# A change to a kernel

A Trainium2 kernel in Tile for eight cores. Each change is traced through the code before it is run; then its result is given, and at the end why.

## The inputs

From the reference program:

~~~python
D_MODEL = 2048
BATCH = 1
SEQ = 256
DEPTH = 1
MIX_WIDTH = D_MODEL
GDN_WIDTH = MIX_WIDTH // 2
POOL_WIDTH = MIX_WIDTH - GDN_WIDTH
GDN_HEAD_DIM = 128
GDN_HEADS = GDN_WIDTH // GDN_HEAD_DIM
CONV_K = 4
CHUNK = 64
POOL_WINDOWS = (2, 4, 8, 16)
POOL_GROUPS = len(POOL_WINDOWS)
POOL_GROUP_DIM = POOL_WIDTH // POOL_GROUPS
MEM_LEN = 256
XATTN_HEADS = 4
XATTN_HEAD_DIM = D_MODEL // XATTN_HEADS
D_FF = 4 * D_MODEL
IN_COLS = 4 * GDN_WIDTH + 2 * GDN_HEADS + POOL_WIDTH
DEEPNORM_ALPHA = (2.0 * DEPTH) ** 0.25
DEEPNORM_BETA = (8.0 * DEPTH) ** -0.25
LN_EPS = 1e-5
NORM_EPS = 1e-6
kernel_name = "hybrid_gdn_pool_deepnorm_layer"
~~~

The reference program's inputs, by name, type and shape, before any split over the cores:

~~~text
x: bfloat16 [1, 256, 2048]
mem: bfloat16 [1, 256, 2048]
w_in: bfloat16 [1, 2048, 5136]
conv_w: bfloat16 [1, 4, 3072]
a_log: bfloat16 [1, 8]
dt_bias: bfloat16 [1, 8]
gdn_norm_w: bfloat16 [1, 128]
pool_w: bfloat16 [1, 4, 256, 256]
pool_scale: bfloat16 [1, 1024]
w_out: bfloat16 [1, 2048, 2048]
ln1_g: bfloat16 [1, 2048]
ln1_b: bfloat16 [1, 2048]
xq_w: bfloat16 [1, 2048, 2048]
xk_w: bfloat16 [1, 2048, 2048]
xv_w: bfloat16 [1, 2048, 2048]
xo_w: bfloat16 [1, 2048, 2048]
ln2_g: bfloat16 [1, 2048]
ln2_b: bfloat16 [1, 2048]
w_up: bfloat16 [1, 2048, 8192]
w_down: bfloat16 [1, 8192, 2048]
ln3_g: bfloat16 [1, 2048]
ln3_b: bfloat16 [1, 2048]
~~~

## The kernel

This version passes the check below. Parts that the changes do not touch are left out, as marked.

~~~python
import math
import numpy as np
import ml_dtypes
import concourse.bass as bass
from concourse import mybir
from concourse.libnrt import PhysicalAddress, get_dma_mask_from_physical, logical_to_physical_core_id
BF = mybir.dt.bfloat16
F32 = mybir.dt.float32
ACT = mybir.ActivationFunctionType
ALU = mybir.AluOpType
AX = mybir.AxisListType
ALPHA = 2.0 ** 0.25
LN_EPS = 1e-5
NORM_EPS = 1e-6
GROUPS = [list(range(8))]
def input_shard_spec():
    a8 = ("core_a", "core_b", "hbm")
    a4 = ("core_a", "core_b")
    return {
        "a_log": (None, a8),
        "dt_bias": (None, a8),
        "pool_w": (None, a4, None, "hbm"),
# ... lines 23 to 33 left out
    }
def _pack(parts, dt):
    offs, cols, o = {}, [], 0
    for k, v in parts.items():
        v = np.asarray(v, np.float32)
        offs[k] = (o, v.shape[1])
        cols.append(v)
        o += v.shape[1]
    return np.concatenate(cols, 1).astype(dt), offs
def _tables():
    i = np.arange(128)
    r, c = i[:, None], i[None, :]
    parts = {"ones": np.ones((128, 128))}
    parts["tri"] = (r <= c)
    parts["low"] = (r > c)
    for s in (1, 2, 4, 8, 16, 32, 64):
        parts[f"mt{s}"] = (r // (2 * s) == c // (2 * s)) & ((c // s) % 2 == 1) & ((r // s) % 2 == 0)
    parts["m1"] = parts["mt1"].T
    parts["mean128"] = np.full((128, 128), 1.0 / 128)
    x = np.arange(240)[None, :]
    parts["shift"] = (x == 112 + r % 16)
# ... lines 55 to 59 left out
    for k, nm in enumerate(("selm", "selv")):
        m = np.zeros((128, 128))
        m[k:16:2] = 1.0 / 2048
        parts[nm] = m
    parts["selc"] = np.stack([parts["selm"][:, 0], parts["selv"][:, 0]], 1)
    tb, offs = _pack(parts, ml_dtypes.bfloat16)
# ... lines 66 to 68 left out
    band = np.zeros((8, 256, 256), np.float32)
# ... lines 70 to 76 left out
        band[k] = m / np.minimum(t[None, :] + 1, win) - np.eye(256)
    return tb, offs, tf, foffs, core, band.astype(ml_dtypes.bfloat16), np.eye(128).astype(ml_dtypes.bfloat16)
def kernel(tc, ins, outs):
    nc = tc.nc
    tb, offs, tf, foffs, core_np, band_np, id_np = _tables()
    tb_d = nc.inline_tensor(tb, name="tbl_bf")
    id_d = nc.inline_tensor(id_np, name="tbl_id")
    tf_d = nc.inline_tensor(tf, name="tbl_f")
    core_d = nc.inline_tensor(core_np, name="tbl_core")
    band_d = nc.inline_tensor(band_np, name="tbl_band")
    pid = nc.sync.partition_id()
    pair = nc.s_assert_within(pid >> 1, 0, 3)
    par = nc.s_assert_within(pid & 1, 0, 1)
    parS = nc.s_assert_within(nc.scalar.partition_id() & 1, 0, 1)
    parV = nc.s_assert_within(nc.vector.partition_id() & 1, 0, 1)
    V, S, G, T = nc.vector, nc.scalar, nc.gpsimd, nc.tensor
    dma, gdma = nc.sync.dma_start, nc.gpsimd.dma_start
    ET = mybir.EngineType
    def copyS(out, in_, scale=1.0):
        return S.activation(out, in_, ACT.Identity, scale=scale)
    def copyV(out, in_):
        return V.tensor_copy(out, in_)
    def mm(out, lhsT, rhs, start=True, stop=True):
        return T.matmul(out, lhsT, rhs, start=start, stop=stop)
    def evac(n, out, in_):
        (copyS if n % 2 else copyV)(out, in_)
    def after(a, b):
        tc.add_manual_dep(a.ins, b.ins.name, mybir.DependencyInfo(mybir.DependencyClass.Sync, mybir.DependencyReason.DATA),
                          reason="bounded DMA queue")
        return a
    paced = []
    def pdma(w, **kw):
        d = dma(**kw)
        if len(paced) >= w:
            after(d, paced[-w])
        paced.append(d)
    def gate(ap):
        G.memset(ap, 0.0)
    units, posts = [], []
    def fill(n):
        while n > 0 and (units or posts):
            due = [q for q in posts if q[0] <= 0 or not units]
            if due:
                posts.remove(due[0])
                due[0][1]()
                continue
            units.pop(0)()
            for q in posts:
                q[0] -= 1
            n -= 1
    def drain():
        while units or posts:
            fill(1)
    def job(fns, post, lag=4):
        last = fns[-1]
        def tail():
            last()
            for n, p in enumerate(post if isinstance(post, list) else [post]):
                posts.append([p[0], p[1]] if isinstance(p, tuple) else [lag + 3 * n, p])
        units.extend(fns[:-1] + [tail])
    with tc.sbuf_pool(name="per", bufs=1) as per, tc.psum_pool(name="psF", bufs=4) as psF, \
            tc.psum_pool(name="psC", bufs=4) as psC, \
            tc.manual_schedule(engines={ET.PE, ET.Activation, ET.DVE, ET.Pool, ET.SP}):
        def bankF(nm):
            return psF.tile([128, 512], F32, name=nm, tag="F")
        def bankC(nm):
            return psC.tile([128, 512], F32, name=nm, tag="C")
        def bankT(nm, f=False):
            return (psF if f else psC).tile([128, 1024], BF, name=nm, tag="F" if f else "C")
        identt = per.tile([128, 128], BF, name="identt")
        tbl = per.tile([128, tb.shape[1]], BF, name="tbl")
        tfl = per.tile([128, tf.shape[1]], F32, name="tfl")
        cor = per.tile([128, 18], F32, name="cor")
        ident = identt[:]
        def cb(k, p=128):
            o, n = offs[k]
            return tbl[0:p, o:o + n]
        def cf(k, p=128):
            o, n = foffs[k]
            return tfl[0:p, o:o + n]
        def bc(ap, n):
            return ap.unsqueeze(1).to_broadcast([128, n, 128])
        scr = per.tile([128, 4], F32, name="scr")
        warmt = per.tile([128, 256], BF, name="warmt")
        V.memset(warmt[:], 0.0)
        V.memset(scr[:], 0.0)
        def warm(n):
            b = bankC("warm")
            for k in range(n):
                mm(b[:, 0:256], warmt[:, 0:128], warmt[:])
# ... lines 167 to 169 left out
        epc = per.tile([128, 4], F32, name="epc")
# ... lines 171 to 173 left out
        E_L2, E_RMS, E_LN, E_ONE = range(4)
        def powr(out, in_, eps, p):
            S.activation(out, in_, ACT.Ln, bias=epc[:, eps:eps + 1])
            S.activation(out, out, ACT.Exp, scale=p)
        wout = per.tile([128, 16, 256], BF, name="wout", tag="w3")
        xo = per.tile([128, 16, 256], BF, name="xo", tag="w2")
        wq = [per.tile([128, 16, 256], BF, name=f"wq{a}", tag=f"w{a}") for a in range(2)]
        Ko = per.tile([128, 2, 256], BF, name="Ko")
        rx = {n: per.tile([128, 256], BF, name="rx_" + n) for n in "kvqz"}
        rx["K"] = per.tile([128, 2, 256], BF, name="rx_K")
        rx["p"] = per.tile([128, 2, 256], BF, name="rx_p")
        rx["b"] = per.tile([128, 4], F32, name="rx_b")
        Va = per.tile([128, 8, 2, 256], BF, name="Va")
        U = per.tile([128, 8, 256], BF, name="U")
        Mg = per.tile([128, 8, 256], BF, name="Mg")
        Mp = per.tile([128, 8, 256], BF, name="Mp")
        H1 = [per.tile([128, 8, 130], BF, name=f"H1{i}") for i in range(2)]
        S1 = per.tile([16, 512], BF, name="S1")
        S2 = per.tile([16, 512], BF, name="S2")
        PT = per.tile([128, 8, 2, 128], BF, name="PT")
        H2 = [per.tile([128, 8, 258], BF, name=f"H2{i}") for i in range(2)]
        res = per.tile([128, 512], BF, name="res")
        rcv = [per.tile([128, 512], BF, name=f"rcv{j}") for j in range(8)]
        FG = [per.tile([128, 4, 256], BF, name=f"FG{j}") for j in range(4)]
        cols = per.tile([128, 128], F32, name="cols")
        xown = per.tile([128, 2, 256], BF, name="xown")
        lnr = per.tile([8, 4, 256], BF, name="lnr")
        shared = [Va, Mg, Mp, S1, S2, PT, res] + H1 + H2 + rcv + FG + list(rx.values())
        cctx = tc.collective(replica_groups=GROUPS, shared_outs=[t[:] for t in shared], sems=len(shared))
        with cctx as cc:
            sem_of = {id(t): cc.sems[n] for n, t in enumerate(shared)}
            def bcast(dst, src, tile_, **pat):
                s = sem_of[id(tile_)]
                inc = cc.remote_dma_broadcast_einops(dst, src, remote_sem=s, **pat)
                cc.wait_inc(s, inc, acquire=[dst])
            def p2p(n, src):
                dst = rx[n]
                s = sem_of[id(dst)]
                for arm in tc.SwitchCoreId([ET.Pool], n=512):
                    to = logical_to_physical_core_id(arm.logical ^ 1, arm.node_id_4, trn_type="TRN2")
                    pa = PhysicalAddress.from_phys(to, node_id=arm.node_id_4)
                    mask = get_dma_mask_from_physical(int(arm) % 128, to)
                    assert pa.rid == arm.pa.rid and mask == 0xFFFF
                    cc.remote_dma(dst[:], src, remote_sem=s, pid=pa.pnc, routing_id=pa.rid, dma_engine_mask=mask)
                cc.wait_inc(s, 16, acquire=[dst[:]])
            early = tc.sbuf_pool(name="early", bufs=1)
            ep = early.__enter__()
            wkt = {n: ep.tile([128, 8, 256], BF, name="w_" + n) for n in "kvqz"}
            wp = ep.tile([128, 8, 256], BF, name="wp")
            xT = ep.tile([128, 8, 256], BF, name="xT")
            xb = ep.tile([128, 2, 1024], BF, name="xb")
            xoN = ep.tile([128, 2, 256], BF, name="xoN")
            memT = ep.tile([128, 16, 256], BF, name="memT")
            xk = ep.tile([128, 16, 256], BF, name="xk")
            xv = ep.tile([128, 16, 256], BF, name="xv")
            wba = ep.tile([128, 8, 16], BF, name="wba")
            rows = ep.tile([128, 128], BF, name="rows")
            rowc = ep.tile([12, 128], BF, name="rowc")
            colc = ep.tile([128, 12], F32, name="colc")
            band = ep.tile([128, 2, 256], BF, name="band")
            pw = ep.tile([128, 2, 128], BF, name="pw")
            win = ins["w_in"][0]
            def wcols(start, n):
                return win[:, bass.ds(start, n)].rearrange("(j p) c -> p j c", p=128)
            def wload(t, nm, w=2):
                pdma(w, out=t, in_=ins[nm][0].rearrange("(j p) c -> p j c", p=128))
            sc1 = per.tile([128, 2], BF, name="sc1")
# ... lines 241 to 263 left out
            yy, pads, pps, sqs, snd, own_ = {}, {}, {}, {}, {}, {}
            def pj(n, w, kt, pool=bankF):
                if kt == 0 and w == 0:
                    pps[n] = pool("pj")
                mm(pps[n][:, w * 256:(w + 1) * 256], wkt[n][:, kt, w * 128:(w + 1) * 128], xT[:, kt, :], kt == 0, kt == 7)
            def send(n):
                snd[n] = ep.tile([128, 256], BF, name="snd_" + n, tag="snd" + str("kvqz".index(n) % 2))
                copyS(snd[n][:], pps[n][:, bass.ds(256 - parS * 256, 256)])
                p2p(n, snd[n][:])
                if n != "k":
                    own_[n] = ep.tile([128, 256], BF, name="own_" + n)
                    copyS(own_[n][:], pps[n][:, bass.ds(parS * 256, 256)])
            def padc(n):
                V.tensor_tensor(pads[n][:, 3:259], pps[n][:, bass.ds(parV * 256, 256)] if n == "k" else own_[n][:], rx[n][:], ALU.add)
            def zadd():
                zsum = ep.tile([128, 256], BF, name="zsum")
                V.tensor_tensor(zsum[:], own_["z"][:], rx["z"][:], ALU.add)
                pps["z"] = zsum
            for n in "kvq":
                pads[n] = ep.tile([128, 259], BF, name="pad_" + n)
# ... lines 284 to 296 left out
            ba = ep.tile([128, 4, 8], F32, name="ba")
            bas = ep.tile([128, 8], F32, name="bas")
# ... lines 299 to 303 left out
            pdma(2, out=tbl[:], in_=tb_d[:, :])
            pdma(2, out=wkt["q"][:], in_=wcols(pair * 256, 256))
            for n, nm in enumerate(("ln2_g", "ln2_b")):
                dma(out=rows[20 + 2 * n:22 + 2 * n, :], in_=ins[nm][0, bass.ds(pid * 256, 256)].rearrange("(a b) -> a b", b=128))
            pdma(2, out=wp[:], in_=wcols(pair * 256 + 4112, 256))
            pdma(2, out=wkt["z"][:], in_=wcols(pair * 256 + 3072, 256))
            pdma(2, out=band[:], in_=band_d[bass.ds(pid, 1), :, :].rearrange("o (h p) c -> p (o h) c", p=128))
            mb = ep.tile([128, 2, 2048], BF, name="mb")
            pdma(2, out=pw[:], in_=ins["pool_w"][0, 0].rearrange("(j p) c -> p j c", p=128))
            for h in range(2):
                pdma(2, out=mb[:, h, :], in_=ins["mem"][0, h * 128:(h + 1) * 128, :])
            def wload2(t, nm):
                for e in range(2):
                    pdma(2, out=t[:, 8 * e:8 * e + 8, :], in_=ins[nm][0, e * 1024:(e + 1) * 1024, :].rearrange("(j p) c -> p j c", p=128))
            wload2(xk, "xk_w")
            pdma(2, out=tfl[:], in_=tf_d[:, :])
            pdma(2, out=xoN[:], in_=ins["x"][0][:, bass.ds(pid * 256, 256)].rearrange("(h p) c -> p h c", p=128))
            wload2(wout, "w_out")
            wload2(xv, "xv_w")
            for a, o in enumerate((par * 256, 256 - par * 256)):
                for e in range(2):
                    pdma(2, out=wq[a][:, 8 * e:8 * e + 8, :], in_=ins["xq_w"][0, e * 1024:(e + 1) * 1024, bass.ds(o, 256)].rearrange("(j p) c -> p j c", p=128))
            for n, nm in enumerate(("ln2_g", "ln2_b", "ln3_g", "ln3_b")):
                pdma(2, out=lnr[:, n, :], in_=ins[nm][0].rearrange("(a b) -> a b", a=8))
            sc1f = ep.tile([128, 2], F32, name="sc1f")
            copyS(sc1f[:], sc1[:])
            def col(n):
                return cols[:, n:n + 1]
            dg = ep.tile([128, 12, 128], BF, name="dg")
            def taps(s, E):
                for j in range(4):
                    E.tensor_scalar(dg[:, 4 * s + j, :], ident, colc[:, 3 * j + s:3 * j + s + 1], None, ALU.mult)
            taps(1, V)
            sc1e = ep.tile([128, 1], F32, name="sc1e")
# ... lines 338 to 341 left out
            spu = ep.tile([128, 6], F32, name="spu")
            V.tensor_scalar(spu[:, 0:2], bav[:, 1, :], sc1f[:, 1:2], None, ALU.add)
            V.scalar_tensor_tensor(spu[:, 2:4], spu[:, 0:2], -1.0, spu[:, 0:2], ALU.mult, ALU.min)
            def cv(n, s, j, pool=bankF):
                if j == 0:
                    pps[n] = pool("pc")
                mm(pps[n][:, 0:256], dg[:, 4 * s + j, :], pads[n][:, j:j + 256], j == 0, j == 3)
            ths = {}
            def silu(n, fin=None):
                def a():
                    ths[n] = ep.tile([128, 256], F32, name="th", tag="th", bufs=2)
                    S.activation(ths[n][:], pps[n][:, 0:256], ACT.Exp, scale=-1.0)
                def b():
                    S.activation(ths[n][:], ths[n][:], ACT.Ln, bias=epc[:, E_ONE:E_ONE + 1])
                def c():
                    yy[n] = ep.tile([128, 256], BF, name="y_" + n)
                    S.activation(ths[n][:], ths[n][:], ACT.Exp, scale=-1.0)
                    V.tensor_tensor(yy[n][:], pps[n][:, 0:256], ths[n][:], ALU.mult)
                    if fin:
                        fin()
                return [a, b, c]
            def square(n):
                sqs[n] = ep.tile([128, 256], BF, name="sq_" + n, tag="sq")
                V.tensor_tensor(sqs[n][:], yy[n][:], yy[n][:], ALU.mult)
            def norm(n, pool):
                ss = pool("ss")
                mm(ss[:, 0:256], cb("ones"), sqs[n][:])
                return ss
            def l2n(n, ss):
                rs = ep.tile([128, 256], F32, name="rs_" + n, tag="rs")
                powr(rs[:], ss[:, 0:256], E_L2, -0.5)
                o = ep.tile([128, 256], BF, name="n_" + n)
                V.tensor_tensor(o[:], yy[n][:], rs[:], ALU.mult)
                return o
            kp, state = {}, {}
            def setq():
                state["qn"] = l2n("q", state["ssq"])
            def ssq():
                state["ssq"] = norm("q", bankF)
            vb = ep.tile([128, 2, 128], BF, name="vb")
            def vtr():
                t = bankT("tr", True)
                for h in range(2):
                    T.transpose(t[:, h * 128:(h + 1) * 128], yy["v"][:, h * 128:(h + 1) * 128], ident)
                state["vt"] = t
            def vbs():
                for h in range(2):
                    V.tensor_scalar(vb[:, h, :], state["vt"][:, h * 128:(h + 1) * 128], beta[:, h:h + 1], None, ALU.mult)
            kdec = ep.tile([128, 128], BF, name="kdec")
            kbe = ep.tile([128, 128], BF, name="kbe")
            def ktr():
                t = bankT("tr", True)
                for h in range(2):
                    T.transpose(t[:, h * 128:(h + 1) * 128], kn[:, h * 128:(h + 1) * 128], ident)
                state["kt"] = t
            def kds():
                V.tensor_scalar(kdec[:], state["kt"][:, 0:128], ex2[:, 128:129], None, ALU.mult)
                V.tensor_scalar(kbe[:], state["kt"][:, 128:256], bes[:], None, ALU.mult)
            aT = ep.tile([128, 2, 128], BF, name="aT")
            qe = ep.tile([128, 128], BF, name="qe")
            def aqm():
                aq = bankF("aqp")
                for h in range(2):
                    hs = slice(h * 128, (h + 1) * 128)
                    mm(aq[:, hs], kn[:, hs], state["qn"][:, hs])
                state["aq"] = aq
            def aqs():
                V.scalar_tensor_tensor(aT[:], state["aq"][:, 0:256].rearrange("p (a b) -> p a b", a=2), sc, MB[:], ALU.mult, ALU.mult)
                V.tensor_tensor(qe[:], state["qn"][:, 128:256], qe_row[:], ALU.mult)
            zz = ep.tile([128, 256], BF, name="zz")
            def zpost():
                V.tensor_scalar(zz[:], yy["z"][:], col(12), None, ALU.mult)
            pt_ = ep.tile([128, 2, 256], BF, name="pt_")
            pld = ep.tile([128, 2, 256], BF, name="pld")
            mx = ep.tile([128, 256], BF, name="mx")
            def ppm(h, kt):
                if kt == 0 and h == 0:
                    state["pp"] = bankF("pp")
                mm(state["pp"][:, h * 256:(h + 1) * 256], xT[:, kt, h * 128:(h + 1) * 128], wp[:, kt, :], kt == 0, kt == 7)
            def psend():
                snd["p"] = ep.tile([128, 512], BF, name="snd_p")
                copyS(snd["p"][:], state["pp"][:])
                p2p("p", snd["p"][:].rearrange("p (a b) -> p a b", a=2))
            def padd():
                V.tensor_tensor(pt_[:].rearrange("p a b -> p (a b)"), snd["p"][:], rx["p"][:].rearrange("p a b -> p (a b)"), ALU.add)
            def xot():
                t = bankT("tr", True)
                for i in range(2):
                    for h in range(2):
                        T.transpose(t[:, i * 256 + h * 128:i * 256 + (h + 1) * 128], xoN[:, h, i * 128:(i + 1) * 128], ident)
                state["xo"] = t
            def xop():
                copyV(xown[:].rearrange("p a b -> p (a b)"), state["xo"][:, 0:512])
            def bandm(ct, h):
                if ct == 0 and h == 0:
                    state["pq"] = bankF("pq")
                mm(state["pq"][:, ct * 256:(ct + 1) * 256], pt_[:, h, ct * 128:(ct + 1) * 128], band[:, h, :], h == 0, h == 1)
            def pwm(ct):
                if ct == 0:
                    state["pm"] = bankF("pm")
                mm(state["pm"][:, 0:256], pw[:, ct, :], pld[:, ct, :], ct == 0, ct == 1)
            def pmpost():
                S.activation(mx[:], state["pm"][:, 0:256], ACT.Identity, scale=col(13))
                bcast(Mp[:], mx[:], Mp, repeat="R p f -> S p R f")
            def mtr(b, h, j):
                if j == 0:
                    state["mt"] = bankT("tr", True)
                for e in range(2):
                    kt = b * 8 + j + e
                    T.transpose(state["mt"][:, (j + e) * 128:(j + e + 1) * 128], mb[:, h, kt * 128:(kt + 1) * 128], ident)
            def mtpost(b, h):
                t = state["mt"]
                return lambda: evac(1, memT[:, b * 8:(b + 1) * 8, h * 128:(h + 1) * 128], t[:].rearrange("p (j c) -> p j c", j=8))
            kvs = ep.tile([128, 2, 256], BF, name="kvs")
            def kvm(w, i, kt):
                if i == 0 and kt == 0:
                    state["pk", w] = bankF("pk")
                mm(state["pk", w][:, i * 256:(i + 1) * 256], (xk, xv)[w][:, kt, i * 128:(i + 1) * 128], memT[:, kt, :], kt == 0, kt == 15)
            def kvpost(w):
                if w == 0:
                    copyS(Ko[:].rearrange("p a b -> p (a b)"), state["pk", w][:])
                    p2p("K", Ko[:])
                    state["Ksent"] = True
                else:
                    copyS(kvs[:].rearrange("p a b -> p (a b)"), state["pk", w][:])
                    bcast(Va[:], kvs[:], Va, repeat="R p a f -> S p R a f")
            def memjob(b, h):
                us = [lambda j=j: mtr(b, h, j) for j in range(0, 8, 2)]
                def post():
                    t = state["mtb"].pop(0)[:].rearrange("p (j c) -> p j c", j=8)
                    for e in range(2):
                        evac(e, memT[:, b * 8 + e * 4:b * 8 + e * 4 + 4, h * 128:(h + 1) * 128], t[:, e * 4:e * 4 + 4])
                last = us[-1]
                def l2():
                    last()
                    state.setdefault("mtb", []).append(state["mt"])
                job(us[:-1] + [l2], post, 2)
            kvu = [[lambda w=w, i=i, kt=kt: kvm(w, i, kt) for i in range(2) for kt in range(16)] for w in range(2)]
            def pjob(n, fin):
                if n == "p":
                    job([lambda h=h, kt=kt: ppm(h, kt) for h in range(2) for kt in range(8)], [(3, psend), (29, padd)])
                    return
                job([lambda w=w, kt=kt: pj(n, w, kt) for w in range(2) for kt in range(8)], [(3, lambda: send(n))] + fin)
            def rtr():
                t = bankT("tr", True)
                T.transpose(t[:, 0:128], rows[:], ident)
                state["rows"] = t
            def rcp():
                copyS(cols[:], state["rows"][:, 0:128])
            beta = ep.tile([128, 2], F32, name="beta")
            nbeta = ep.tile([128, 2], F32, name="nbeta")
            graw = ep.tile([128, 2], F32, name="graw")
# ... lines 494 to 505 left out
            ks[1]()
            fill(8)
            ghl = ep.tile([128, 4], BF, name="ghl")
            copyV(ghl[:, 0:2], graw[:])
            V.tensor_tensor(ghl[:, 2:4], graw[:], ghl[:, 0:2], ALU.subtract)
            gN = ep.tile([128, 4, 128], BF, name="gN", tag="gN")
            V.tensor_tensor(gN[:], bc(cb("low"), 4), ghl[:].unsqueeze(2).to_broadcast([128, 4, 128]), ALU.mult)
# ... lines 513 to 518 left out
            dB = ep.tile([128, 2, 128], BF, name="dB")
# ... lines 520 to 523 left out
            for h in range(2):
                mm(p1[:, h * 128:(h + 1) * 128], gN[:, h, :], cb("tri"), True, False)
                mm(p1[:, h * 128:(h + 1) * 128], gN[:, 2 + h, :], cb("tri"), False, True)
            mm(p1[:, 256:512], cb("ones"), dB[:].rearrange("p a b -> p (a b)"))
            posts.append([30, lambda: padc("v")])
            units.append(rtr)
            posts.append([4, rcp])
            posts.append([16, lambda: taps(2, V)])
            pjob("q", [(26, lambda: padc("q"))])
            pjob("p", None)
            job([lambda j=j: cv("v", 2, j) for j in range(4)], silu("v"))
            pjob("z", [(26, zadd), (30, zs[0]), (33, zs[1]), (36, zs[2])])
            rs = ep.tile([128, 256], F32, name="rs_k", tag="rs")
            S.activation(rs[:], ss[:, 0:256], ACT.Ln, bias=epc[:, E_L2:E_L2 + 1])
            S.activation(rs[:], rs[:], ACT.Exp, scale=-0.5)
            eg = ep.tile([128, 4], F32, name="eg")
            S.activation(eg[:, 0:2], graw[:], ACT.Exp)
            ex1 = ep.tile([128, 2, 128], BF, name="ex1")
            S.activation(ex1[:].rearrange("p a b -> p (a b)"), p1[:, 0:256], ACT.Exp)
            kn = ep.tile([128, 256], BF, name="kn")
            V.tensor_tensor(kn[:], yy["k"][:], rs[:], ALU.mult)
            fill(4)
            KKp = bankC("KKp")
            for h in range(2):
                hs = slice(h * 128, (h + 1) * 128)
                mm(KKp[:, hs], kn[:, hs], kn[:, hs])
            MA = ep.tile([128, 2, 128], BF, name="MA")
            V.tensor_tensor(MA[:].rearrange("p a b -> p (a b)"), ex1[:].rearrange("p a b -> p (a b)"), p1[:, 256:512], ALU.mult)
            V.tensor_tensor(eg[:, 2:4], eg[:, 0:2], nbeta[:], ALU.mult)
            MC = ep.tile([128, 2, 128], BF, name="MC")
            for h in range(2):
                V.tensor_scalar(MC[:, h, :], cb("m1"), eg[:, 2 + h:3 + h], None, ALU.mult)
            XX = ep.tile([128, 2, 2, 128], BF, name="XX0", tag="XX", bufs=2)
            tmpx = ep.tile([128, 2, 2, 128], BF, name="tmpx", tag="gN")
            lv = (2, 4, 8, 16, 32, 64)
            AT = {s: ep.tile([128, 2, 128], BF, name=f"AT{s}") for s in lv}
            def mkat(s):
                V.tensor_tensor(AT[s][:], LT[:], bc(cb(f"mt{s}"), 2), ALU.mult)
            LT = ep.tile([128, 2, 128], BF, name="LT", tag="LT")
            V.tensor_tensor(LT[:].rearrange("p a b -> p (a b)"), KKp[:, 0:256], MA[:].rearrange("p a b -> p (a b)"), ALU.mult)
            V.tensor_tensor(tmpx[:, :, 0, :], KKp[:, 0:256].rearrange("p (a b) -> p a b", a=2), MC[:], ALU.mult)
            V.tensor_tensor(tmpx[:, :, 1, :], LT[:], bc(cb("mt1"), 2), ALU.mult)
            V.tensor_tensor(XX[:].rearrange("p a b c -> p (a b) c"), tmpx[:].rearrange("p a b c -> p (a b) c"), bc(ident, 4), ALU.add)
            mkat(2)
            gB = ep.tile([128, 2, 128], BF, name="gB")
            for e in range(2):
                V.tensor_scalar(gB[:, e, :], cb("ones"), ghl[:, 2 * e + 1:2 * e + 2], None, ALU.mult)
            sc = 128.0 ** -0.5
            fill(6)
            p2 = bankC("p2")
            mm(p2[:, 0:128], gB[:, 0, :], cb("tri"), True, False)
            mm(p2[:, 0:128], gB[:, 1, :], cb("tri"), False, True)
            for e, (m, c) in enumerate((("low", 0), ("tri", 1))):
                mm(p2[:, 128 + e:129 + e], cb(m), ghl[:, c:c + 1], True, False)
                mm(p2[:, 128 + e:129 + e], cb(m), ghl[:, 2 + c:3 + c], False, True)
            MB = ep.tile([128, 2, 128], BF, name="MB")
            bes = ep.tile([128, 1], F32, name="bes")
            qe_row = ep.tile([128, 128], BF, name="qe_row")
            ex2 = ep.tile([128, 130], F32, name="ex2")
            def gates2():
                S.activation(ex2[:], p2[:, 0:130], ACT.Exp)
                V.tensor_tensor(bes[:], beta[:, 1:2], ex2[:, 129:130], ALU.mult)
                V.tensor_scalar(qe_row[:], ex2[:, 0:128], sc, None, ALU.mult)
                V.tensor_tensor(MB[:], ex1[:], bc(cb("tri"), 2), ALU.mult)
# ... lines 588 to 606 left out
            def cp(h, out, in_):
                (copyV if h == 0 else copyS)(out, in_)
            FILL = 5
            for s in lv:
                nxt = ep.tile([128, 2, 2, 128], BF, name="XX", tag="XX", bufs=2)
                ypt = ep.tile([128, 2, 128], BF, name="Yt", tag="Yt", bufs=2)
# ... lines 613 to 646 left out
            u1 = ep.tile([128, 128], BF, name="u1")
            nw2 = ep.tile([128, 128], BF, name="nw2")
# ... lines 649 to 653 left out
            s1 = ep.tile([128, 128], BF, name="s1")
# ... lines 655 to 660 left out
            vn = ep.tile([128, 128], BF, name="vn")
# ... lines 662 to 666 left out
            osq = ep.tile([128, 256], BF, name="osq", tag="KK")
            S.activation(osq[:], op[:, 0:256], ACT.Square)
            ozz = ep.tile([128, 256], BF, name="ozz", tag="LT")
# ... lines 670 to 673 left out
            rms = ep.tile([128, 256], F32, name="rms", tag="rs")
            powr(rms[:], msp[:, 0:256], E_RMS, -0.5)
            og = ep.tile([128, 256], BF, name="og")
            V.tensor_tensor(og[:], ozz[:], rms[:], ALU.mult)
            bcast(Mg[:], og[:], Mg, repeat="R p f -> S p R f")
            while "Ksent" not in state:
                fill(1)
            h1p = per.tile([128, 2, 256], BF, name="h1p")
            src1 = [per.tile([128, 8, 130], BF, name=f"src1{i}") for i in range(2)]
            sq1 = per.tile([128, 2, 256], BF, name="sq1")
# ... lines 684 to 689 left out
            def stats(hp_, sq, dst, nm):
                ps = bankC("st")
                for i in range(2):
                    mm(ps[0:2, 0:256], cb("e01")[:, 0:2], hp_[:, i, :], i == 0, False)
                    mm(ps[0:2, 0:256], cb("e01")[:, 2:4], sq[:, i, :], False, i == 1)
                st = per.tile([2, 512], BF, name=nm)
                copyV(st[:, 0:256], ps[0:2, 0:256])
                V.tensor_tensor(st[:, 256:512], ps[0:2, 0:256], st[:, 0:256], ALU.subtract)
                bcast(dst[:], st[:], dst, repeat="R p f -> S (R p) f")
# ... lines 699 to 711 left out
            fill(10)
            stats(h1p, sq1, S1, "st1")
            drain()
            early.__exit__(None, None, None)
            latec = tc.sbuf_pool(name="late", bufs=1, reuse_waits="tile")
            lp = latec.__enter__()
            wup = [lp.tile([128, 16, 256], BF, name=f"wup{j}") for j in range(4)]
            wdn = []
            def ldup(j):
                pdma(2, out=wup[j][:], in_=ins["w_up"][0, :, j * 256:(j + 1) * 256].rearrange("(j p) c -> p j c", p=128))
            def lddn(j):
                wdn.append(per.tile([128, 8, 512], BF, name=f"wdn{j}", tag=f"w{(0, 1, 3, 2)[j]}"))
                pdma(2, out=wdn[j][:], in_=ins["w_down"][0, :, j * 512:(j + 1) * 512].rearrange("(j p) c -> p j c", p=128))
            ff = lp.tile([128, 8, 256], BF, name="ff")
            lnb = lp.tile([128, 4, 256], F32, name="lnb")
            gate(wup[0][0:1, 0, 0:1])
            for j in range(2):
                ldup(j)
            def um(hm, mt, ht):
                if mt == 0 and ht == 0:
                    state["u", hm] = bankF("pu")
                mm(state["u", hm][:, mt * 256:(mt + 1) * 256], Va[:, 2 * hm + ht // 2, ht % 2, mt * 128:(mt + 1) * 128],
                   xo[:, 4 * hm + ht, :], ht == 0, ht == 3)
            def upost(hm):
                return lambda: copyS(U[:, 2 * hm:2 * hm + 2, :].rearrange("p a b -> p (a b)"), state["u", hm][:])
            warm(12)
            qT = lp.tile([128, 4, 128], BF, name="qT")
            pqs = []
            def bstats(stt, nm):
                pb = bankC("pb")
                for e, k in enumerate(("selm", "selv")):
                    mm(pb[:, e * 256:(e + 1) * 256], cb(k, 16), stt[:, 0:256], True, False)
                    mm(pb[:, e * 256:(e + 1) * 256], cb(k, 16), stt[:, 256:512], False, True)
                m = lp.tile([128, 256], F32, name=nm + "m")
                v = lp.tile([128, 256], F32, name=nm + "v")
                V.tensor_scalar(m[:], pb[:, 0:256], -1.0, None, ALU.mult)
                V.tensor_tensor(v[:], m[:], m[:], ALU.mult)
                V.scalar_tensor_tensor(v[:], v[:], -1.0, pb[:, 256:512], ALU.mult, ALU.add)
                sd = lp.tile([128, 256], F32, name=nm + "s")
                powr(sd[:], v[:], E_LN, 0.5)
                return m, v, sd
            mv = lp.tile([128, 8], F32, name="mv")
            own = bass.ds(parV * 128, 128)
            def qevac(hc):
                gq = lp.tile([128, 2], F32, name="gq", tag="gq", bufs=2)
                qa = lp.tile([128, 128], F32, name="qa", tag="qa", bufs=2)
                copyS(gq[:], pqs[hc][:, 128:130])
                V.scalar_tensor_tensor(qa[:], sd1[:, own], gq[:, 1:2], pqs[hc][:, 0:128], ALU.mult, ALU.add)
                V.scalar_tensor_tensor(qT[:, hc, :], nm1[:, own], gq[:, 0:1], qa[:], ALU.mult, ALU.add)
            def qmm(hc, i):
                if i == 0:
                    pqs.append(bankF("pq"))
                for r in range(8):
                    mm(pqs[hc][:, 0:130], wq[hc // 2][:, 2 * r + i, (hc % 2) * 128:(hc % 2 + 1) * 128], H1[i][:, r, :], i == 0 and r == 0, i == 1 and r == 7)
            for hc in range(4):
                qmm(hc, 0)
            qmm(0, 1)
            qmm(1, 1)
            nm1, v1, sd1 = bstats(S1, "b1")
            qmm(2, 1)
            qevac(0)
            qmm(3, 1)
            qevac(1)
            pcs = bankC("pcs")
            for th in range(2):
                mm(pcs[:, 2 * th:2 * th + 2], S1[:, th * 128:(th + 1) * 128], cb("selc", 16), True, False)
                mm(pcs[:, 2 * th:2 * th + 2], S1[:, 256 + th * 128:384 + th * 128], cb("selc", 16), False, True)
            qevac(2)
            qevac(3)
            copyV(mv[:, 0:2], pcs[:, bass.ds(parV * 2, 2)])
            V.tensor_tensor(mv[:, 2:3], mv[:, 0:1], mv[:, 0:1], ALU.mult)
            V.tensor_tensor(mv[:, 3:4], mv[:, 1:2], mv[:, 2:3], ALU.subtract)
            powr(mv[:, 5:6], mv[:, 3:4], E_LN, -0.5)
            V.tensor_scalar(mv[:, 5:6], mv[:, 5:6], 512.0 ** -0.5, None, ALU.mult)
            for hm in range(4):
                job([lambda hm=hm, mt=mt, ht=ht: um(hm, mt, ht) for mt in range(2) for ht in range(4)], upost(hm))
            fill(6)
            pS = bankC("pS")
            for hc in range(4):
                mm(pS[:, 0:256], qT[:, hc, :], (Ko, rx["K"])[hc // 2][:, hc % 2, :], hc == 0, hc == 3)
            smx = lp.tile([128, 4], F32, name="smx")
            V.reduce_max(smx[:, 0:1], pS[:, 0:256], AX.X)
            V.tensor_scalar(smx[:, 1:2], smx[:, 0:1], mv[:, 5:6], -1.0, ALU.mult, ALU.mult)
            Pe = lp.tile([128, 256], F32, name="Pe")
# ... lines 796 to 798 left out
            Pn = lp.tile([128, 256], BF, name="Pn")
# ... lines 800 to 803 left out
            PTs = lp.tile([128, 256], BF, name="PTs")
            copyV(PTs[:], t[:, 0:256])
            bcast(PT[:].rearrange("p r a b -> p r (a b)"), PTs[:], PT, repeat="R p f -> S p R f")
            r1 = lp.tile([128, 256], F32, name="r1")
            powr(r1[:], v1[:], E_LN, -0.5)
            ah1 = lp.tile([128, 2, 256], F32, name="ah1")
            agb = lp.tile([128, 4], F32, name="agb")
# ... lines 811 to 815 left out
            h2p = lp.tile([128, 2, 256], BF, name="h2p")
            sq2 = lp.tile([128, 2, 256], BF, name="sq2")
            src2 = lp.tile([128, 2, 258], BF, name="src2")
# ... lines 819 to 840 left out
            srcr = lp.tile([128, 512], BF, name="srcr")
# ... lines 842 to 849 left out
            resf = lp.tile([128, 2, 2], F32, name="resf")
            rm = lp.tile([128, 2, 2], F32, name="rm")
            rr = lp.tile([128, 2, 4], F32, name="rr")
            r2 = [lp.tile([128, 256], F32, name=f"r2_{th}") for th in range(2)]
            def residual():
                for th in range(2):
                    rv = res[:, th * 256:(th + 1) * 256]
                    jk = lp.tile([128, 256], F32, name="jk", tag="jk", bufs=2)
                    V.reduce_sum(resf[:, th, 0:1], rv, AX.X)
                    S.activation(jk[:], rv, ACT.Square, accum_out=resf[:, th, 1:2])
# ... lines 860 to 873 left out
            for f in range(8):
# ... lines 875 to 878 left out
                if f == 0:
                    nm2, v2, sd2 = bstats(S2, "b2")
                gw = lp.tile([128, 2], F32, name="gw", tag="gw", bufs=3)
                copyS(gw[:], pu[:, 256:258])
                ta = lp.tile([128, 256], F32, name="ta", tag="ta", bufs=3)
# ... lines 884 to 890 left out
            def down(th, *cbks):
# ... lines 892 to 898 left out
                for cbk in cbks:
                    n = th * 4 + cbk
                    sd = lp.tile([128, 512], BF, name="sd", tag="sd", bufs=4)
                    evac(n, sd[:], pds[cbk][:])
                    bcast(rcv[n][:], sd[:], rcv[n], rearrange="R (S p) f -> S (R p) f")
            y = [lp.tile([128, 256], F32, name=f"yf{th}") for th in range(2)]
            ys = [lp.tile([128, 8], F32, name=f"ys{th}") for th in range(2)]
            yg = [lp.tile([128, 256], F32, name=f"yg{th}") for th in range(2)]
            fin = [lp.tile([128, 256], BF, name=f"fin{th}") for th in range(2)]
            pz = [None, None]
            def red(th, cbk):
                if cbk == 0:
                    pz[th] = bankC("pz")
                for e in range(2):
                    seg = 2 * cbk + e
                    o = offs["shift"][0] + 112 - 16 * seg
                    mm(pz[th][:, 0:256], tbl[:, o:o + 128], rcv[th * 4 + cbk][:, e * 256:(e + 1) * 256], seg == 0, seg == 7)
            def lnA(th):
                V.scalar_tensor_tensor(y[th][:], pz[th][:, 0:256], rr[:, th, 3:4], r2[th][:], ALU.mult, ALU.add, accum_out=ys[th][:, 0:1])
                jk = lp.tile([128, 256], F32, name="jk", tag="jk", bufs=2)
                S.activation(jk[:], y[th][:], ACT.Square, accum_out=ys[th][:, 1:2])
                V.tensor_tensor(yg[th][:], y[th][:], lnb[:, 2, :], ALU.mult)
            def lnB(th):
                pr = bankC("pr2")
                a = ys[th]
                mm(pr[:, 0:2], cf("nrowm"), a[:, 0:2])
                copyV(a[:, 2:4], pr[:, 0:2])
                V.tensor_tensor(a[:, 4:5], a[:, 2:3], a[:, 2:3], ALU.mult)
                V.scalar_tensor_tensor(a[:, 5:6], a[:, 3:4], -1.0, a[:, 4:5], ALU.mult, ALU.subtract)
                powr(a[:, 6:7], a[:, 5:6], E_LN, -0.5)
                V.scalar_tensor_tensor(y[th][:], lnb[:, 2, :], a[:, 2:3], yg[th][:], ALU.mult, ALU.add)
                V.scalar_tensor_tensor(fin[th][:], y[th][:], a[:, 6:7], lnb[:, 3, :], ALU.mult, ALU.add)
            def gather(th):
                for e in range(2):
                    g = FG[2 * th + e]
                    bcast(g[:], fin[th][64 * e:64 * e + 64, :], g, repeat="R (s p) f -> S (R p) s f", sizes={"s": 4})
            def store(th):
                for e in range(2):
                    dma(out=outs[0][0, th * 128:(th + 1) * 128, e * 1024:(e + 1) * 1024], in_=FG[2 * th + e][:].rearrange("p s f -> p (s f)"))
# ... lines 938 to 958 left out
~~~

## The check

Each version is built for the chip and then run in the instruction-level simulator with its race detector on. The run must end, and the outputs must be finite and agree with the reference within bounds. A version can fail by a data race, a semaphore race, a deadlock, NaN or inf, wrong values, a read of memory that it has not written, or a refusal by the build. The simulator fills memory that was never written with NaN and refuses most reads of bytes that still belong to an earlier tile. Tile gives a tile its slot at its first write; tiles of one tag take their slots in the order in which the code first writes them, while other ready work may be reordered; a deadlock over slots is found when the kernel is built.

## Change 1, to the kernel above

~~~diff
--- before.py
+++ after.py
@@ -46,9 +46,11 @@
     parts = {"ones": np.ones((128, 128))}
     parts["tri"] = (r <= c)
     parts["low"] = (r > c)
+    mts = {}
     for s in (1, 2, 4, 8, 16, 32, 64):
-        parts[f"mt{s}"] = (r // (2 * s) == c // (2 * s)) & ((c // s) % 2 == 1) & ((r // s) % 2 == 0)
-    parts["m1"] = parts["mt1"].T
+        mts[f"mt{s}"] = (r // (2 * s) == c // (2 * s)) & ((c // s) % 2 == 1) & ((r // s) % 2 == 0)
+    parts["m1"] = mts["mt1"].T
+    parts.update(mts)
     parts["mean128"] = np.full((128, 128), 1.0 / 128)
     x = np.arange(240)[None, :]
     parts["shift"] = (x == 112 + r % 16)
@@ -218,10 +220,9 @@
                 cc.wait_inc(s, 16, acquire=[dst[:]])
             early = tc.sbuf_pool(name="early", bufs=1)
             ep = early.__enter__()
-            wkt = {n: ep.tile([128, 8, 256], BF, name="w_" + n) for n in "kvqz"}
-            wp = ep.tile([128, 8, 256], BF, name="wp")
+            wkt = {n: ep.tile([128, 8, 256], BF, name="w_" + n, tag="w_" + n) for n in "kvq"}
             xT = ep.tile([128, 8, 256], BF, name="xT")
-            xb = ep.tile([128, 2, 1024], BF, name="xb")
+            xb = ep.tile([128, 2, 1024], BF, name="xb", tag="xb")
             xoN = ep.tile([128, 2, 256], BF, name="xoN")
             memT = ep.tile([128, 16, 256], BF, name="memT")
             xk = ep.tile([128, 16, 256], BF, name="xk")
@@ -301,30 +302,35 @@
                                 cor[:, o:o + 8].unsqueeze(1).to_broadcast([128, 4, 8]), ALU.mult)
                 V.reduce_sum(bas[:, 4 * w:4 * w + 4], ba[:], AX.X)
             p2p("b", bas[:, 0:4])
-            pdma(2, out=tbl[:], in_=tb_d[:, :])
+            tsp = offs["mt4"][0]
+            dma(out=tbl[:, 0:tsp], in_=tb_d[:, 0:tsp])
             pdma(2, out=wkt["q"][:], in_=wcols(pair * 256, 256))
+            pdma(2, out=tbl[:, tsp:], in_=tb_d[:, tsp:])
             for n, nm in enumerate(("ln2_g", "ln2_b")):
                 dma(out=rows[20 + 2 * n:22 + 2 * n, :], in_=ins[nm][0, bass.ds(pid * 256, 256)].rearrange("(a b) -> a b", b=128))
+            wp = ep.tile([128, 8, 256], BF, name="wp", tag="xb")
             pdma(2, out=wp[:], in_=wcols(pair * 256 + 4112, 256))
+            wkt["z"] = ep.tile([128, 8, 256], BF, name="w_z", tag="w_k")
             pdma(2, out=wkt["z"][:], in_=wcols(pair * 256 + 3072, 256))
-            pdma(2, out=band[:], in_=band_d[bass.ds(pid, 1), :, :].rearrange("o (h p) c -> p (o h) c", p=128))
+            dma(out=band[:], in_=band_d[bass.ds(pid, 1), :, :].rearrange("o (h p) c -> p (o h) c", p=128))
             mb = ep.tile([128, 2, 2048], BF, name="mb")
-            pdma(2, out=pw[:], in_=ins["pool_w"][0, 0].rearrange("(j p) c -> p j c", p=128))
+            dma(out=pw[:], in_=ins["pool_w"][0, 0].rearrange("(j p) c -> p j c", p=128))
             for h in range(2):
                 pdma(2, out=mb[:, h, :], in_=ins["mem"][0, h * 128:(h + 1) * 128, :])
             def wload2(t, nm):
                 for e in range(2):
                     pdma(2, out=t[:, 8 * e:8 * e + 8, :], in_=ins[nm][0, e * 1024:(e + 1) * 1024, :].rearrange("(j p) c -> p j c", p=128))
             wload2(xk, "xk_w")
-            pdma(2, out=tfl[:], in_=tf_d[:, :])
-            pdma(2, out=xoN[:], in_=ins["x"][0][:, bass.ds(pid * 256, 256)].rearrange("(h p) c -> p h c", p=128))
+            dma(out=tfl[:], in_=tf_d[:, :])
+            dma(out=xoN[:], in_=ins["x"][0][:, bass.ds(pid * 256, 256)].rearrange("(h p) c -> p h c", p=128))
             wload2(wout, "w_out")
             wload2(xv, "xv_w")
-            for a, o in enumerate((par * 256, 256 - par * 256)):
+            def ldq(a, o):
                 for e in range(2):
                     pdma(2, out=wq[a][:, 8 * e:8 * e + 8, :], in_=ins["xq_w"][0, e * 1024:(e + 1) * 1024, bass.ds(o, 256)].rearrange("(j p) c -> p j c", p=128))
+            ldq(0, par * 256)
             for n, nm in enumerate(("ln2_g", "ln2_b", "ln3_g", "ln3_b")):
-                pdma(2, out=lnr[:, n, :], in_=ins[nm][0].rearrange("(a b) -> a b", a=8))
+                dma(out=lnr[:, n, :], in_=ins[nm][0].rearrange("(a b) -> a b", a=8))
             sc1f = ep.tile([128, 2], F32, name="sc1f")
             copyS(sc1f[:], sc1[:])
             def col(n):
@@ -505,6 +511,15 @@
             ks[0]()
             ks[1]()
             fill(8)
+            posts.append([26, lambda: padc("v")])
+            pjob("q", [(24, lambda: padc("q"))])
+            units.append(rtr)
+            posts.append([24, rcp])
+            posts.append([22, lambda: taps(2, V)])
+            pjob("p", None)
+            job([lambda j=j: cv("v", 2, j) for j in range(4)], silu("v"))
+            pjob("z", [(26, zadd), (36, zs[0]), (39, zs[1]), (42, zs[2])])
+            fill(8)
             ghl = ep.tile([128, 4], BF, name="ghl")
             copyV(ghl[:, 0:2], graw[:])
             V.tensor_tensor(ghl[:, 2:4], graw[:], ghl[:, 0:2], ALU.subtract)
@@ -525,14 +540,6 @@
                 mm(p1[:, h * 128:(h + 1) * 128], gN[:, h, :], cb("tri"), True, False)
                 mm(p1[:, h * 128:(h + 1) * 128], gN[:, 2 + h, :], cb("tri"), False, True)
             mm(p1[:, 256:512], cb("ones"), dB[:].rearrange("p a b -> p (a b)"))
-            posts.append([30, lambda: padc("v")])
-            units.append(rtr)
-            posts.append([4, rcp])
-            posts.append([16, lambda: taps(2, V)])
-            pjob("q", [(26, lambda: padc("q"))])
-            pjob("p", None)
-            job([lambda j=j: cv("v", 2, j) for j in range(4)], silu("v"))
-            pjob("z", [(26, zadd), (30, zs[0]), (33, zs[1]), (36, zs[2])])
             rs = ep.tile([128, 256], F32, name="rs_k", tag="rs")
             S.activation(rs[:], ss[:, 0:256], ACT.Ln, bias=epc[:, E_L2:E_L2 + 1])
             S.activation(rs[:], rs[:], ACT.Exp, scale=-0.5)
@@ -542,7 +549,7 @@
             S.activation(ex1[:].rearrange("p a b -> p (a b)"), p1[:, 0:256], ACT.Exp)
             kn = ep.tile([128, 256], BF, name="kn")
             V.tensor_tensor(kn[:], yy["k"][:], rs[:], ALU.mult)
-            fill(4)
+            fill(7)
             KKp = bankC("KKp")
             for h in range(2):
                 hs = slice(h * 128, (h + 1) * 128)
@@ -569,7 +576,7 @@
             for e in range(2):
                 V.tensor_scalar(gB[:, e, :], cb("ones"), ghl[:, 2 * e + 1:2 * e + 2], None, ALU.mult)
             sc = 128.0 ** -0.5
-            fill(6)
+            fill(10)
             p2 = bankC("p2")
             mm(p2[:, 0:128], gB[:, 0, :], cb("tri"), True, False)
             mm(p2[:, 0:128], gB[:, 1, :], cb("tri"), False, True)
@@ -676,6 +683,8 @@
             og = ep.tile([128, 256], BF, name="og")
             V.tensor_tensor(og[:], ozz[:], rms[:], ALU.mult)
             bcast(Mg[:], og[:], Mg, repeat="R p f -> S p R f")
+            gate(wq[1][0:1, 0, 0:1])
+            ldq(1, 256 - par * 256)
             while "Ksent" not in state:
                 fill(1)
             h1p = per.tile([128, 2, 256], BF, name="h1p")
@@ -711,6 +720,54 @@
             wload(xo[:], "xo_w")
             fill(10)
             stats(h1p, sq1, S1, "st1")
+            qT = per.tile([128, 4, 128], BF, name="qT")
+            pqs = []
+            def bstats(stt, nm, lp):
+                pb = bankC("pb")
+                for e, k in enumerate(("selm", "selv")):
+                    mm(pb[:, e * 256:(e + 1) * 256], cb(k, 16), stt[:, 0:256], True, False)
+                    mm(pb[:, e * 256:(e + 1) * 256], cb(k, 16), stt[:, 256:512], False, True)
+                m = lp.tile([128, 256], F32, name=nm + "m")
+                v = lp.tile([128, 256], F32, name=nm + "v")
+                V.tensor_scalar(m[:], pb[:, 0:256], -1.0, None, ALU.mult)
+                V.tensor_tensor(v[:], m[:], m[:], ALU.mult)
+                V.scalar_tensor_tensor(v[:], v[:], -1.0, pb[:, 256:512], ALU.mult, ALU.add)
+                sd = lp.tile([128, 256], F32, name=nm + "s")
+                powr(sd[:], v[:], E_LN, 0.5)
+                return m, v, sd
+            mv = per.tile([128, 8], F32, name="mv")
+            own = bass.ds(parV * 128, 128)
+            def qevac(hc):
+                gq = per.tile([128, 2], F32, name="gq", tag="gq", bufs=2)
+                qa = per.tile([128, 128], F32, name="qa", tag="qa", bufs=2)
+                copyS(gq[:], pqs[hc][:, 128:130])
+                V.scalar_tensor_tensor(qa[:], sd1[:, own], gq[:, 1:2], pqs[hc][:, 0:128], ALU.mult, ALU.add)
+                V.scalar_tensor_tensor(qT[:, hc, :], nm1[:, own], gq[:, 0:1], qa[:], ALU.mult, ALU.add)
+            def qmm(hc, i):
+                if i == 0:
+                    pqs.append((bankC if hc == 3 else bankF)("pq"))
+                for r in range(8):
+                    mm(pqs[hc][:, 0:130], wq[hc // 2][:, 2 * r + i, (hc % 2) * 128:(hc % 2 + 1) * 128], H1[i][:, r, :], i == 0 and r == 0, i == 1 and r == 7)
+            for hc in range(4):
+                qmm(hc, 0)
+            qmm(0, 1)
+            qmm(1, 1)
+            nm1, v1, sd1 = bstats(S1, "b1", per)
+            qmm(2, 1)
+            qevac(0)
+            qmm(3, 1)
+            qevac(1)
+            pcs = bankC("pcs")
+            for th in range(2):
+                mm(pcs[:, 2 * th:2 * th + 2], S1[:, th * 128:(th + 1) * 128], cb("selc", 16), True, False)
+                mm(pcs[:, 2 * th:2 * th + 2], S1[:, 256 + th * 128:384 + th * 128], cb("selc", 16), False, True)
+            qevac(2)
+            qevac(3)
+            copyV(mv[:, 0:2], pcs[:, bass.ds(parV * 2, 2)])
+            V.tensor_tensor(mv[:, 2:3], mv[:, 0:1], mv[:, 0:1], ALU.mult)
+            V.tensor_tensor(mv[:, 3:4], mv[:, 1:2], mv[:, 2:3], ALU.subtract)
+            powr(mv[:, 5:6], mv[:, 3:4], E_LN, -0.5)
+            V.tensor_scalar(mv[:, 5:6], mv[:, 5:6], 512.0 ** -0.5, None, ALU.mult)
             drain()
             early.__exit__(None, None, None)
             latec = tc.sbuf_pool(name="late", bufs=1, reuse_waits="tile")
@@ -734,58 +791,8 @@
                    xo[:, 4 * hm + ht, :], ht == 0, ht == 3)
             def upost(hm):
                 return lambda: copyS(U[:, 2 * hm:2 * hm + 2, :].rearrange("p a b -> p (a b)"), state["u", hm][:])
-            warm(12)
-            qT = lp.tile([128, 4, 128], BF, name="qT")
-            pqs = []
-            def bstats(stt, nm):
-                pb = bankC("pb")
-                for e, k in enumerate(("selm", "selv")):
-                    mm(pb[:, e * 256:(e + 1) * 256], cb(k, 16), stt[:, 0:256], True, False)
-                    mm(pb[:, e * 256:(e + 1) * 256], cb(k, 16), stt[:, 256:512], False, True)
-                m = lp.tile([128, 256], F32, name=nm + "m")
-                v = lp.tile([128, 256], F32, name=nm + "v")
-                V.tensor_scalar(m[:], pb[:, 0:256], -1.0, None, ALU.mult)
-                V.tensor_tensor(v[:], m[:], m[:], ALU.mult)
-                V.scalar_tensor_tensor(v[:], v[:], -1.0, pb[:, 256:512], ALU.mult, ALU.add)
-                sd = lp.tile([128, 256], F32, name=nm + "s")
-                powr(sd[:], v[:], E_LN, 0.5)
-                return m, v, sd
-            mv = lp.tile([128, 8], F32, name="mv")
-            own = bass.ds(parV * 128, 128)
-            def qevac(hc):
-                gq = lp.tile([128, 2], F32, name="gq", tag="gq", bufs=2)
-                qa = lp.tile([128, 128], F32, name="qa", tag="qa", bufs=2)
-                copyS(gq[:], pqs[hc][:, 128:130])
-                V.scalar_tensor_tensor(qa[:], sd1[:, own], gq[:, 1:2], pqs[hc][:, 0:128], ALU.mult, ALU.add)
-                V.scalar_tensor_tensor(qT[:, hc, :], nm1[:, own], gq[:, 0:1], qa[:], ALU.mult, ALU.add)
-            def qmm(hc, i):
-                if i == 0:
-                    pqs.append(bankF("pq"))
-                for r in range(8):
-                    mm(pqs[hc][:, 0:130], wq[hc // 2][:, 2 * r + i, (hc % 2) * 128:(hc % 2 + 1) * 128], H1[i][:, r, :], i == 0 and r == 0, i == 1 and r == 7)
-            for hc in range(4):
-                qmm(hc, 0)
-            qmm(0, 1)
-            qmm(1, 1)
-            nm1, v1, sd1 = bstats(S1, "b1")
-            qmm(2, 1)
-            qevac(0)
-            qmm(3, 1)
-            qevac(1)
-            pcs = bankC("pcs")
-            for th in range(2):
-                mm(pcs[:, 2 * th:2 * th + 2], S1[:, th * 128:(th + 1) * 128], cb("selc", 16), True, False)
-                mm(pcs[:, 2 * th:2 * th + 2], S1[:, 256 + th * 128:384 + th * 128], cb("selc", 16), False, True)
-            qevac(2)
-            qevac(3)
-            copyV(mv[:, 0:2], pcs[:, bass.ds(parV * 2, 2)])
-            V.tensor_tensor(mv[:, 2:3], mv[:, 0:1], mv[:, 0:1], ALU.mult)
-            V.tensor_tensor(mv[:, 3:4], mv[:, 1:2], mv[:, 2:3], ALU.subtract)
-            powr(mv[:, 5:6], mv[:, 3:4], E_LN, -0.5)
-            V.tensor_scalar(mv[:, 5:6], mv[:, 5:6], 512.0 ** -0.5, None, ALU.mult)
             for hm in range(4):
                 job([lambda hm=hm, mt=mt, ht=ht: um(hm, mt, ht) for mt in range(2) for ht in range(4)], upost(hm))
-            fill(6)
             pS = bankC("pS")
             for hc in range(4):
                 mm(pS[:, 0:256], qT[:, hc, :], (Ko, rx["K"])[hc // 2][:, hc % 2, :], hc == 0, hc == 3)
@@ -877,7 +884,7 @@
                     for r in range(8):
                         mm(pu[:, 0:258], wup[f // 2][:, 2 * r + i, (f % 2) * 128:(f % 2 + 1) * 128], H2[i][:, r, :], i == 0 and r == 0, i == 1 and r == 7)
                 if f == 0:
-                    nm2, v2, sd2 = bstats(S2, "b2")
+                    nm2, v2, sd2 = bstats(S2, "b2", lp)
                 gw = lp.tile([128, 2], F32, name="gw", tag="gw", bufs=3)
                 copyS(gw[:], pu[:, 256:258])
                 ta = lp.tile([128, 256], F32, name="ta", tag="ta", bufs=3)
~~~

### Trace

1. The diff, in order:
 - `_tables`: `m1` is packed before the `mt*` masks.
 - `wkt` loses `z`; `w_*` and `xb` get explicit tags. `wp` takes tag `xb`, `w_z` takes tag `w_k`.
 - The `tbl` load is split at `offs["mt4"][0]`; several `pdma` become `dma`; `ldq` is split, so `wq[1]` is not loaded yet.
 - The jobs for q, rows, p, v-conv and z move ahead of `ghl`, with new lags and an extra `fill(8)`; `fill(4)` becomes 7 and `fill(6)` becomes 10.
 - `gate(wq[1]...)` and `ldq(1, ...)` follow the `Mg` broadcast.
 - `qT`, `bstats`, `mv`, `gq`, `qa`, `qmm` and the rest move before `drain()`, into `per`; `pqs[3]` goes to tag C.
 - `warm(12)` and one `fill(6)` go; `bstats(S2, "b2", lp)`.

2. Tables. The new order is ones, tri, low, m1, mt1, mt2, mt4 and on. Every 128-wide mask is looked up through `offs[k]`, so positions follow names. `mts["mt1"].T` is the same matrix as before. `tsp` = 6*128 = 768. The first DMA covers columns 0..767, the second the rest; together they cover every column. Readers depend on the bytes they touch, so `cb("mt4")` or `selm` waits for the second DMA. The two DMAs do not overlap. Values are unchanged.

3. Does `wp` overwrite `xb` too early? Both are 4096 bytes per partition: 2*1024*2 and 8*256*2. Tag `xb` has one slot, and `wp` gets it at its `pdma`, after every accessor of `xb` has released it. The `ba`/`bas` work in front of `p2p("b", ...)` is emitted earlier. What `xb` feeds is partly in omitted lines, but the load of `wp` waits for those readers. Could that wait block for ever? SP would hold `wp` and later loads; the readers would have to need one of those later loads. The next printed loads are `z`, `band`, `pw`, `mb`, `xk`, `tfl`, `xoN`, `wout`, `xv`, `wq[0]`, `lnr`: none feeds beta or `xT`.

4. `w_z` on tag `w_k`: `pj("k", ...)` reads `wkt["k"]`. SP waits until PE has finished these. `pj("k")` needs only `wkt["k"]` and `xT`, loaded in front. No printed loop reads `wkt["z"]` before it is assigned: `pj` looks it up when its unit runs, and `pjob("z")` is queued much later. The wait is satisfiable and orders the write after the reads.

5. The changed `dma` calls lose their pacing edge and leave `paced`, so some later `pdma` calls are paced against other loads; only pacing changes. Their destinations (`band`, `pw`, `tfl`, `xoN`, `lnr`) are single-use tiles with tracked readers, so data dependencies remain.

6. Post countdowns: does any post run before its producer? Let R be the `v` projection units left when the block is queued. Units then run as R of v, 16 of q, `rtr`, 16 of p, 4 of cv, 16 of z.
 - `rtr` is unit R+17; `rcp` is due after unit 24. It needs R <= 7.
 - In the passing version `rtr` was queued behind the remaining v units with `rcp` at 4, so there R was at most 3. Omitted lines lie between the two places, so R here may differ by any fill there; the printed `fill(8)` already stands ahead of the new place. With v's 16 units mostly consumed, R is small. This is not fully provable on the printed lines, and nothing printed contradicts it.
 - `send("v")` is called directly, behind the extra `fill(8)`; `padc("v")` is at 26, so `own_["v"]` exists.
 - `taps(2, V)` at 22 and `padc("v")` at 26 both precede cv, whose first unit is R+34.
 - q's tail at R+16: `send` at +3, `padc` at +24.
 - z's tail at R+53: `send` at +3, `zadd` at +26, `zs` at +36, +39, +42, in order.

7. Is `zz` ready before `ozz`? With R = 0, `zs[2]` is due at unit 95 instead of 53+36 = 89. Printed fills after queueing rise from 4+6 = 10 to 8+7+10 = 25. The margin grows by 15 against 6 more units. Consumers of `yy["v"]`, `qn` and `cols` also see their producers relatively earlier.

8. F banks (four) over these jobs, R = 0: pj q lives units 1-19, rows tr 17-24, pp 18-36, pc v 34 to about 47, pj z 38-56. At 18-19: q, rows, pp = 3. At 38: pc, pj z, and pp just gone. An unsent v bank at the start adds one until `send("v")`, behind the extra `fill(8)`. Never above four. Tag `th` has two buffers: v's silu closes near 47 and z's opens at 89, so v and z do not overlap; q's alone can sit beside one of them.

9. `gate(wq[1][0:1, 0, 0:1])` is a Pool memset in SBUF, which is legal. It is the first write of `wq[1]`; no printed tile owns tag `w1` before. The first DMA of `ldq(1, ...)` overwrites it and waits on it. SP blocks there until Pool has passed the `Mg` broadcast; `og` needs no load that SP issues later. `qmm(2, 0)` is emitted afterwards and waits for the DMA. No Pool compute instruction reads the memset, so no GPSIMD core can read it stale.

10. Does moving `qmm` before `drain()` exhaust banks? Pending units there should be the remaining `kvm(1, ...)`, which hold one F bank `pk`. `pqs[0..2]` take three F banks, `pqs[3]` one C bank. F total is 4. A second pending F bank would deadlock, since its evacuation is emitted in `drain()`, behind `qevac` on ACT. The loop `while "Ksent" not in state` empties everything up to `kvpost(0)`, so pk 0 and the `mt` banks queued ahead of it are gone. The omitted h1 lines evacuate their sums to build `src1` before `stats`. On C: `pq` 3, `pb`, `pcs`, with `st` already read = at most 4. `pb` is released by `bstats` itself.

11. Accumulation: each `pqs` bank has `start` only at i = 0, r = 0, and `stop` at i = 1, r = 7. Four banks, so no flag clears another group's bits. `nm1` and `sd1` are bound before the first `qevac` is called. `v1` stays live in `per` for `r1`.

12. Remote order: `S1` and `H1` are broadcast before these reads, and their arrivals gate the readers. `Va`'s broadcast in `drain()` now merely comes after the query block; no core needs `Va` to send `S1`. There is no cycle between cores.

13. Space: `per` gains 1024 + 3*1024 + 32 + 64 + 1024 = 5216 bytes; `early` loses 8192. In the late phase the same 5216 leave `lp`. No growth.

14. Removed `fill(6)`: 32 `um` units start later. `U`'s consumers lie in omitted lines, as does whatever empties the queue; nothing printed shows a count that needs those six. Removed `warm(12)` wrote a bank that nobody reads; no wait rode on it that another tile needs.

15. Weighing: the riskiest new access is `pqs` taking three F banks beside the open `pk`. It closes with `(bankC if hc == 3 else bankF)("pq")`, which keeps F at four. Second is `rcp` at 24 against `rtr` at R+17, which holds for a small R. The slot reuses are closed by tag waits. Forecast: the version should pass, with residual risk in omitted fill counts.

Verdict before the run: it passes the check (chance of passing: 75 in 100).

### Result

The version passed the check.

## Why change 1 passed

A near version deadlocked:

~~~text
concourse.bass_interp.DeadlockException: Deadlock detected!
Tile pq_4548 (needed by I-4549, InstMatmult from kernel.py::102) is waiting for a slot of tag 'F' of pool 'psF' (bufs=4); all of that tag's slots are held by pk_3921, pq_4521, pq_4530, pq_4539.
If the tiles on a line above must be live at the same time, raise bufs= for their tag or give some of them another tag.
Core 0, ins I-4550, InstMatmult from kernel.py::102 deadlocked waiting for instruction I-4549, InstMatmult from kernel.py::102 to start in instruction I-4550
Core 0, ins I-4551, InstMatmult from kernel.py::102 deadlocked waiting for instruction I-4550, InstMatmult from kernel.py::102 to start in instruction I-4551
[cut]
~~~

From that version to this one:

~~~diff
--- before.py
+++ after.py
@@ -746,5 +746,5 @@
             def qmm(hc, i):
                 if i == 0:
-                    pqs.append(bankF("pq"))
+                    pqs.append((bankC if hc == 3 else bankF)("pq"))
                 for r in range(8):
                     mm(pqs[hc][:, 0:130], wq[hc // 2][:, 2 * r + i, (hc % 2) * 128:(hc % 2 + 1) * 128], H1[i][:, r, :], i == 0 and r == 0, i == 1 and r == 7)
~~~

The tightest place is tag `F` of `psF`, which has `bufs=4`. The moved query block now stands before `drain()`, so the second memory projection is not yet finished: `kvm` with `w` = 1 has opened its `bankF("pk")`, and the bank is released only after the `copyS` in `kvpost(1)`, which `drain()` emits later.

The four `qmm(hc, 0)` calls open four accumulators. None can be released before its `qevac`, which needs `qmm(hc, 1)` and `bstats`, both written after all four are opened. With `pk` that makes five live banks. `(bankC if hc == 3 else bankF)("pq")` sends the fourth to tag `C`, so `F` holds `pk` and three `pq`, exactly four.

The near version had `bankF("pq")` for all four. Its message names the holders `pk_3921, pq_4521, pq_4530, pq_4539` and the waiter `pq_4548`: PE waits for a slot that only instructions behind it can free. The rule, that a tile gets its slot at its first write and waits for a release, comes from the statement of the check and from the message.

In the kernel before the change the block stood after `drain()`, which had closed `pk`; four `F` banks were then free.

On a chip. No chip run of this version is shown, and a pass in the simulator leaves that open.

The trace in hindsight. Step 10 decided it: it counted the open `pk` plus `pqs[0..2]` as four and sent `pqs[3]` to `C`; the near version's message names just those holders.

Step 13 holds: `per` gains 5216 bytes while `early`, still open there, loses 8192, and `lp` loses the same tiles later, so the total does not grow.

Step 7 is false for `cols`: `rcp` moves from a count of 4 to 24, 20 units later, while the printed fills gain only 15, so on the printed lines `cols` comes relatively later, not earlier; the pass shows that this did no harm.

Steps 6 to 8 also count each lag that a job's tail queues one unit too long, because `fill` decrements `posts` after the tail's own unit: a lag of 3 runs out two units after the tail. The orders that these steps conclude do not change.

Step 6 left R open and step 14 left the consumers of `U` open; both rested on left-out lines, as did the evacuation of the h1 sums in step 10. The pass settles these for the simulator.

To carry over. When a block that holds several PSUM accumulators at once is moved ahead of the code that finishes queued jobs, count the banks of each tag, including those a half-emitted job still holds, against `bufs`.
